# Two-layer token mixer with RWKV, attention, HGRN and product-key experts

A Trainium2 kernel in raw Bass, and a series of changes to it. Each change is traced through the code, then its result is given.

The kernel keeps 768 tokens of width 1024 in SBUF and runs two layers over them, each with normalisation, an RWKV branch, an attention branch, an HGRN branch and a routed expert stage. The sync engine streams weight pieces through a ring of four slots. The tensor engine writes projections and scores to PSUM, and the scalar and vector engines move them out and do most of the elementwise work. In the expert stage the pool gathers rows into eight `GB` slots in two groups of four, the vector engine forms dot products and accumulates the result, and the scalar engine applies `Gelu` in between. Counting semaphores order the engines: each compute engine raises its own step count, named marks turn a step into a threshold, and the expert loops compute thresholds on `expert_steps`, `rows_in`, `ids_staged` and `gelu_done` from the trip index.

## The inputs

The reference program's inputs, by name, type and shape:

~~~text
x: float32 [1, 512, 1024]
c: float32 [1, 1024]
ctx: float32 [1, 256, 1024]
c_ctx: float32 [1024]
ada_w: float32 [2, 1024, 6144]
ada_b: float32 [2, 6144]
w_in: float32 [2, 1024, 3712]
rwkv_conv: float32 [2, 3, 768]
rwkv_w0: float32 [2, 2, 256]
rwkv_w2: float32 [2, 2, 32, 256]
rwkv_a0: float32 [2, 256]
rwkv_a2: float32 [2, 32, 256]
rwkv_g2: float32 [2, 64, 256]
rwkv_k_k: float32 [2, 256]
rwkv_k_a: float32 [2, 256]
rwkv_r_k: float32 [2, 256]
rwkv_ln_w: float32 [2, 256]
rwkv_ln_b: float32 [2, 256]
diff_lambda: float32 [2, 4, 64]
diff_subln_w: float32 [2, 128]
hgrn_lb_logits: float32 [2, 256]
hgrn_norm_w: float32 [2, 64]
w_out: float32 [2, 1024, 1024]
ln1_w: float32 [2, 1024]
ln1_b: float32 [2, 1024]
peer_wq: float32 [2, 1024, 2048]
peer_subkeys: float32 [2, 2, 128, 128]
peer_u: float32 [2, 16384, 1024]
peer_v: float32 [2, 16384, 1024]
ln2_w: float32 [2, 1024]
ln2_b: float32 [2, 1024]
~~~

## The kernel

This version passes the check below. Parts that the changes do not touch are left out, as marked.

~~~python
import math
from contextlib import ExitStack
import numpy as np
import concourse.bass as bass
from concourse import mybir
from concourse.bass import IndirectOffsetOnAxis
ALU = mybir.AluOpType
ACT = mybir.ActivationFunctionType
AX = mybir.AxisListType
F32 = mybir.dt.float32
U32 = mybir.dt.uint32
I32 = mybir.dt.int32
U8 = mybir.dt.uint8
P = 128
DEPTH, D, SEQ, CTX = 2, 1024, 512, 256
KB = D // P
T = CTX + SEQ
NT = T // P
CT = CTX // P
GRID_W, HD = 64, 64
BH = 4
LEVELS = 7
HEADS, NKEYS, TOPK = 8, 128, 16
EXPERTS = NKEYS * NKEYS
ALPHA = (2.0 * DEPTH) ** 0.25
EPS, GN_EPS, MIN_FORGET = 1e-5, 64e-5, 1e-30
LN_SHIFT = 50
SCALE = HD ** -0.5
SLOTS = 4
PIECE = 1024
GSLOTS = 8
GROUP = 4
ITER = HEADS * TOPK // (2 * GROUP)
GSTEP = 2 * GROUP + 1
ARENA = 24500
ADA, RW, AQK, AV, HF, HT, WO, WQ = 48, 7, 8, 4, 6, 4, 8, 16
PIECES = ADA + RW + AQK + AV + HF + HT + WO + WQ
C_CONV, C_A0, C_W0, C_KK, C_KA, C_RK, C_ADAB = 0, 18, 20, 24, 26, 28, 30
NCOL = C_ADAB + 48
R_GNW, R_GNB, R_SUB, R_HN, R_LAM = 0, 256, 512, 640, 704
NROW = 960
K_ID, K_ROT, K_ONES, K_BD, K_COS, K_SIN, K_IOTA = 0, 128, 256, 384, 512, 1024, 1536
K_HSEL, K_HALF, K_INV = 1552, 1554, 1556
NCF = K_INV + 2 * LEVELS * P
B_LEV, B_DIAG, B_STRICT, B_INCL = 0, 2 * LEVELS, 2 * LEVELS + 1, 2 * LEVELS + 3
NCB = B_INCL + 2
def orders():
    return [list(range(NT)), list(range(CT))[::-1] + list(range(CT, NT))[::-1]]
class Steps:
    def __init__(self, eng, sem, marks, chained):
        self.eng, self.sem, self.marks, self.chained, self.n = eng, sem, marks, chained, 0
    def __call__(self, ins, *name):
        self.n += 1
        ins.then_inc(self.sem, 1)
        if name:
            self.marks[name] = (self.sem.name, self.n)
        if self.chained:
            self.eng.wait_ge(self.sem, self.n)
def build(nc, a, marks):
    with ExitStack() as ctx:
        def sb(name, n, dt=F32):
            return ctx.enter_context(nc.sbuf_tensor(name, [P, n], dt))
        def sem(name):
            return ctx.enter_context(nc.semaphore(name))
        X = sb("x_tokens", NT * D)
        XT = sb("u_features", KB * T)
        YT = sb("y_features", KB * T)
        CF = sb("consts", NCF)
        CBW = sb("masks", NCB * P // 4, U32)
        CB = CBW[:].bitcast(U8)
        COL = sb("param_cols", NCOL)
        ROW = sb("param_rows", NROW)
        SW = sb("lora_weights", 512)
        SK = sb("subkeys", 2 * NKEYS)
        WR = sb("weight_ring", SLOTS * PIECE)
        MC = sb("mod_cols", 96)
        CC = sb("cond_cols", 2 * KB)
        ST = sb("stats", 64)
        LAM = sb("lambda", 4)
        LB = sb("lower_bounds", 16)
        AR = sb("arena", ARENA)
        PS = ctx.enter_context(nc.psum_tensor("psum", [P, 4096], F32))
        names = ["tensor_steps", "vector_steps", "scalar_steps", "pool_steps", "piece_used", "consts_loaded",
                 "params_loaded", "x_loaded", "ln_rows_loaded", "stored", "ids_staged", "expert_steps", "gelu_done"]
        SEM = {n: sem(n) for n in names}
        piece_in = [sem(f"piece_in{i}") for i in range(SLOTS)]
        rows_in = [sem(f"rows_in{i}") for i in range(GSLOTS)]
        def at(*name):
            if "real" in marks and name not in marks:
                raise KeyError(name)
            s, n = marks.get(name, ("vector_steps", 1))
            return SEM[s], n
        def bank(b, lo=0, hi=512):
            return PS[:, 512 * b + lo:512 * b + hi]
        def cf(k, n=P):
            return CF[:, k:k + n]
        def mask(i):
            return CB[:, i * P:(i + 1) * P]
        def x_tile(t):
            return X[:, t * D:(t + 1) * D]
        def xt(k, lo=0, hi=T):
            return XT[:, k * T + lo:k * T + hi]
        def yt(k, lo=0, hi=T):
            return YT[:, k * T + lo:k * T + hi]
        def turned(b, t):
            return PS[:, 512 * b + 256 + t * P:512 * b + 256 + (t + 1) * P]
        def rep(ap, n):
            return ap.unsqueeze(1).broadcast_to([P, n, ap.shape[-1]])
        def spread(ap, n):
            return ap.unsqueeze(2).broadcast_to([P, ap.shape[-1], n])
        def split(ap, n):
            return ap.rearrange("p (n c) -> p n c", n=n)
        def runs(ap, lev, second):
            return ap.rearrange("p (n two m) -> p n two m", two=2, m=1 << lev)[:, :, second, :]
        def parity_heads(ap):
            return ap.rearrange("p (n two c) -> p two n c", n=2, two=2)
        def parity_banks(b, c):
            return PS[:, 512 * b:512 * b + 1024].rearrange("p (two n) -> p two n", two=2)[:, :, c:c + 256]\
                .rearrange("p two (n c) -> p two n c", n=2)
        def rep4(ap):
            return ap.unsqueeze(1).unsqueeze(1).broadcast_to([P, 2, 2, ap.shape[-1]])
        def tiles(l):
            return list(range(NT)) if l + 1 < DEPTH else list(range(CT, NT))
        ident = cf(K_ID)
        top = [0]
        def take(n):
            v = AR[:, top[0]:top[0] + n]
            top[0] += n
            assert top[0] <= ARENA, top[0]
            return v
        XN = take(NT * D)
        SQ = take(D)
        BC = [take(D) for _ in range(4)]
        LNR = [take(D) for _ in range(2)]
        top[0] = 0
        RAW = take(7 * T)
        CV = take(6 * T)
# ... lines 138 to 141 left out
        RA = YT[:, 2 * T:4 * T]
        VTM = YT[:, 4 * T:6 * T]
        BON = take(24)
        RM = take(48)
        RO = v_
# ... lines 147 to 151 left out
        QA, KA = take(4 * T), take(4 * T)
        VA = take(NT * 512)
        RT = take(SEQ)
        PA = [[take(T) for _ in range(2)] for _ in range(2)]
        PT_ = [take(T) for _ in range(2)]
        OA = take(NT * 512)
        OS = take(NT * 512)
        AST = take(64)
        top[0] = 0
        HQ = take(2 * T)
        HZ = [take(2 * T) for _ in range(2)]
        HK = [take(2 * T) for _ in range(2)]
        HS = take(2 * T)
        HI, HG, HO = take(2 * T), take(2 * T), take(2 * T)
        HM = take(24)
# ... lines 167 to 169 left out
        QT = take(16 * T)
        SC = take(2048)
        CAND = take(2048)
        OH = take(2048)
        SV, SIF = take(256), take(256)
        SI = take(256).bitcast(U32)
        TOP = take(P)
        CI = take(P).bitcast(U32)
        CIJ = take(2 * P).bitcast(U32)
        CF2 = take(2 * P)
        E0 = take(2 * P)
        GS = take(16)
        GATE = take(NT * P)
        IDX = take(NT * P).bitcast(U32)
        U2 = YT
        GB = [XT[:, i * 2048:(i + 1) * 2048] for i in range(3)] + [AR[:, i * 2048:(i + 1) * 2048] for i in range(5)]
        ACC = AR[:, 5 * 2048:5 * 2048 + D]
        assert 5 * 2048 + D <= 16 * T
        JUNK = SC[:, 0:D]
        G2 = [CAND[:, 0:D], SC[:, D:2 * D]]
        LNR2 = [CAND[:, D:2 * D], OH[:, 0:D]]
        SQ2 = OH[:, D:2 * D]
        DOT, GEL, WGT = SV[:, 0:8], SV[:, 16:24], SV[:, 32:40]
        IDS = SIF[:, 0:8].bitcast(U32)
        DUM = SIF[:, 16:17]
        block = ctx.enter_context(nc.Block())
        @block.sync
        def _(sp):
            sp.dma_start(CF[:], a["cf"]).then_inc(SEM["consts_loaded"], 16)
            sp.dma_start(CBW[:], a["cb"]).then_inc(SEM["consts_loaded"], 16)
            sp.dma_start(CC[:], a["cc"]).then_inc(SEM["consts_loaded"], 16)
            xv = X[:].rearrange("p (t n) -> p t n", t=NT)
            sp.dma_start(xv[:, 0:CT, :], a["ctx"].rearrange("b (t p) n -> p (b t) n", p=P)).then_inc(SEM["x_loaded"], 16)
            sp.dma_start(xv[:, CT:NT, :], a["x"].rearrange("b (t p) n -> p (b t) n", p=P)).then_inc(SEM["x_loaded"], 16)
            total = DEPTH * PIECES
            for j in range(SLOTS):
                sp.dma_start(WR[:, j * PIECE:(j + 1) * PIECE], a["ws"][j]).then_inc(piece_in[j], 16)
            with sp.Fori(1, total // SLOTS) as i:
                for j in range(SLOTS):
                    sp.wait_ge(SEM["piece_used"], i * SLOTS + (j + 1 - SLOTS))
                    sp.dma_start(WR[:, j * PIECE:(j + 1) * PIECE],
                                 a["ws"][bass.ds(i * SLOTS + j, 1)].rearrange("a p n -> p (a n)")).then_inc(piece_in[j], 16)
            for n in range(total // SLOTS * SLOTS, total):
                j = n % SLOTS
                sp.wait_ge(SEM["piece_used"], n + 1 - SLOTS)
                sp.dma_start(WR[:, j * PIECE:(j + 1) * PIECE], a["ws"][n]).then_inc(piece_in[j], 16)
            sp.wait_ge(*at("final", DEPTH - 1, NT - 1))
            sp.dma_start(a["out"].rearrange("b (t p) n -> p (b t) n", p=P), xv[:, CT:NT, :]).then_inc(SEM["stored"], 16)
            sp.wait_ge(SEM["stored"], 16)
        @block.tensor
        def _(pe):
            done = Steps(pe, SEM["tensor_steps"], marks, False)
            piece = [0]
            def mm(o, w, x, first=True, last=True):
                return pe.matmul(o, w, x, start=first, stop=last, skip_group_check=True)
            def piece_ready():
                n = piece[0]
                pe.wait_ge(piece_in[n % SLOTS], 16 * (n // SLOTS + 1))
                return WR[:, (n % SLOTS) * PIECE:(n % SLOTS + 1) * PIECE]
            def piece_done(ins, *name):
                piece[0] += 1
                ins.then_inc(SEM["piece_used"], 1)
                if name:
                    marks[name] = ("piece_used", piece[0])
            def project(l, what, count):
                for c in range(count):
                    w = piece_ready()
                    if c >= 2:
                        pe.wait_ge(*at(what + " copied", l, c - 2))
                    p0 = 2 * (c % 2)
                    for o, lo, hi in ((bank(p0, 256, 512), 0, CTX), (bank(p0 + 1), CTX, T)):
                        for k in range(KB):
                            ins = mm(o, w[:, k * P:(k + 1) * P], xt(k, lo, hi), k == 0, k == KB - 1)
                    piece_done(ins, what + " projected", l, c)
            def project_tokens(what, src, ts, *name):
                for c in range(KB // 2):
                    w = piece_ready()
                    for n, t in enumerate(ts):
                        for k in range(2):
                            ins = mm(bank(n), src(2 * c + k, t * P, (t + 1) * P), w[:, k * 512:(k + 1) * 512],
                                     c == 0 and k == 0, c == KB // 2 - 1 and k == 1)
                    piece_done(ins, *(name if c == KB // 2 - 1 else ()))
            def transpose_x(l, what, ts):
                for k in range(KB):
                    if k >= 3:
                        pe.wait_ge(*at(what + " modulated", l, k - 3))
                    for t in ts:
                        if k == 0:
                            pe.wait_ge(*at(what + " normed", l, t))
                        ins = pe.transpose(turned(2 * (k % 3), t), XN[:, t * D + k * P:t * D + (k + 1) * P], ident)
                    done(ins, what + " turned", l, k)
            def broadcast(l, what, firsts, streams):
                for n, s in enumerate(streams):
                    if n:
                        pe.wait_ge(*at(what + " kept", l, streams[0]))
                    for v, first in enumerate(firsts):
                        for k in range(KB):
                            j = 2 * (first + k) + s
                            ins = mm(bank(2 * v + k // 4, (k % 4) * P, (k % 4 + 1) * P),
                                     MC[:, j:j + 1].broadcast_to([P, P]), ident)
                    done(ins, what + " rows", l, s)
            def by_parity(b, h, c):
                return bank(b + h % 2, c + h // 2 * P, c + (h // 2 + 1) * P)
            def head_rows(h):
                return slice(64 * (h % 2), 64 * (h % 2) + 64)
            def block_cols(h):
                return slice((h // 2) * P, (h // 2 + 1) * P)
            pe.wait_ge(SEM["consts_loaded"], 48)
            for l in range(DEPTH):
                streams = [0, 1] if l + 1 < DEPTH else [0]
# ... lines 280 to 319 left out
                pe.wait_ge(*at("rwkv ready", l))
                pe.wait_ge(*at("rwkv v kept", l))
                for i in range(NT):
                    R = [(d, orders()[d][i], rsets[d], 4 * d) for d in range(2)]
# ... lines 324 to 332 left out
                    for d, t, q, b0 in R:
                        pe.wait_ge(*at("rwkv abk kept", l, i, d))
                        for n, (s, m) in enumerate((("tb", "ta"), ("tk", "ta"), ("tb", "tr"), ("tk", "tr"))):
                            for h in range(4):
# ... lines 337 to 339 left out
                    for lev in range(LEVELS):
                        for d, t, q, b0 in R:
                            if lev == 0:
                                pe.wait_ge(*at("rwkv scores kept", l, i, d))
                            else:
                                pe.wait_ge(*at("rwkv T", l, i, d, lev - 1))
# ... lines 346 to 353 left out
                        for d, t, q, b0 in R:
                            pe.wait_ge(*at("rwkv X", l, i, d, lev))
                            left, right = (0, 1) if d == 0 else (1, 0)
                            for h in range(4):
                                c = slice(h * P, (h + 1) * P)
                                G = ident if lev == 0 else q["G"][:, c]
# ... lines 360 to 372 left out
                    for d, t, q, b0 in R:
                        pe.wait_ge(*at("rwkv W kept", l, i, d))
                        for b in range(2):
                            mm(bank(b0 + 1, b * P, (b + 1) * P), q["w"][:, b * P:(b + 1) * P],
# ... lines 377 to 381 left out
                    for d, t, q, b0 in R:
                        pe.wait_ge(*at("rwkv U kept", l, i, d))
                        for b in range(2):
                            c = slice(b * P, (b + 1) * P)
# ... lines 386 to 417 left out
                pe.wait_ge(*at("rope", l, 7))
                pe.wait_ge(*at("attn v kept", l))
                jobs = [(t, h) for t in tiles(l) for h in range(BH)]
                for n in range(len(jobs) + 1):
# ... lines 422 to 455 left out
                project_tokens("hgrn", xt, range(NT), "hgrn ig", l)
                pe.wait_ge(*at("hgrn ig kept", l))
                pe.wait_ge(*at("hgrn ready", l))
                for i in range(NT):
                    R = [(d, orders()[d][i], hsets[d], 4 * d) for d in range(2)]
                    for d, t, q, b0 in R:
                        if i:
                            pe.wait_ge(*at("hgrn state", l, i - 1, d))
                        pe.wait_ge(*at("hgrn scaled", l, i, d))
                        for b in range(2):
                            ins = pe.transpose(bank(b0, b * P, (b + 1) * P), q["kh"][:, b * P:(b + 1) * P], ident)
                        done(ins, "hgrn k turned", l, i, d)
                    for n in range(LEVELS + 1):
                        for d, t, q, b0 in R:
                            if n >= 2:
                                pe.wait_ge(*at("hgrn placed", l, i, d, n - 2))
                            if n == 0:
                                pe.wait_ge(*at("hgrn k kept", l, i, d))
                            if n == 1:
                                pe.wait_ge(*at("hgrn pairs", l, i, d))
                            for h in range(4):
                                rows = head_rows(h)
                                o = by_parity(b0 + 2 * (n % 2), h, 256)
                                c = (h // 2) * T + t * P
                                if n == 0:
                                    ins = mm(o, HK[d][rows, c:c + P], HQ[rows, c:c + P])
                                else:
                                    f = q["dd"][rows, (n - 1) * 256 + (h // 2) * P:(n - 1) * 256 + (h // 2 + 1) * P]
                                    ins = mm(runs(o, n - 1, 1 - d), f, runs(f, n - 1, 1 - d))
                            done(ins, "hgrn level", l, i, d, n)
                    for d, t, q, b0 in R:
                        pe.wait_ge(*at("hgrn placed", l, i, d, LEVELS))
                        for b in range(2):
                            c = slice(b * P, (b + 1) * P)
                            mm(bank(b0 + 2, b * P, (b + 1) * P), q["ktm"][:, c], HI[:, t * 256 + b * P:t * 256 + (b + 1) * P])
                        for b in range(2):
                            c = slice(b * P, (b + 1) * P)
                            mm(bank(b0 + 1, b * P, (b + 1) * P), q["qh"][:, c], q["s"][:, c], True, False)
                            for h in (2 * b, 2 * b + 1):
                                ins = mm(bank(b0 + 1, h * 64, h * 64 + 64), q["at"][:, h * P:(h + 1) * P],
                                         HI[:, t * 256 + h * 64:t * 256 + h * 64 + 64], False, True)
                        done(ins, "hgrn out", l, i, d)
                pe.wait_ge(*at("hgrn y", l))
# ... lines 499 to 503 left out
                broadcast(l, "gate1", [16], streams)
                pe.wait_ge(*at("gate1 kept", l, streams[-1]))
                for half in range(2):
                    if half:
# ... lines 508 to 510 left out
                broadcast(l, "mod2", [24, 32], streams)
                pe.wait_ge(*at("mod2 kept", l, streams[-1]))
                transpose_x(l, "ln2", tiles(l))
                pe.wait_ge(*at("ln2 modulated", l, KB - 1))
                project(l, "peer", WQ)
                pe.wait_ge(*at("peer copied", l, WQ - 1))
                for n, t in enumerate(tiles(l)):
                    if n:
                        pe.wait_ge(*at("peer scores kept", l, tiles(l)[n - 1]))
                    for j in range(2 * HEADS):
                        ins = mm(bank(j // 4, (j % 4) * P, (j % 4 + 1) * P), QT[:, j * T + t * P:j * T + (t + 1) * P],
                                 SK[:, (j % 2) * P:(j % 2 + 1) * P])
                    done(ins, "peer scores", l, t)
                pe.wait_ge(*at("peer scores kept", l, tiles(l)[-1]))
                broadcast(l, "gate2", [40], streams)
        @block.scalar
        def _(act):
            done = Steps(act, SEM["scalar_steps"], marks, True)
            params = [0]
            def load(dst, src):
                act.dma_start(dst, src).then_inc(SEM["params_loaded"], 16)
                params[0] += 16
            def copy(o, i, *name):
                done(act.activation(o, i, ACT.Copy), *name)
            def pair(b, lo=0):
                return PS[:, 512 * b + 256 + lo:512 * b + 1024]
            def stats(l, what, ts, sq):
                for t in ts:
                    if what != "ln1":
                        act.wait_ge(*at(what + " input", l, t))
                    done(act.activation(sq, x_tile(t), ACT.Copy, accum_out=ST[:, t:t + 1]), what + " sum", l, t)
                for t in ts:
                    act.wait_ge(*at(what + " mean", l, t))
                    done(act.activation(sq, x_tile(t), ACT.Square, bias=ST[:, 8 + t:9 + t],
                                        accum_out=ST[:, 16 + t:17 + t]), what + " squares", l, t)
            def rows_kept(l, what, dsts, streams):
                for s in streams:
                    act.wait_ge(*at(what + " rows", l, s))
                    for n, dst in enumerate(dsts(s)):
                        copy(dst, PS[:, 1024 * n:1024 * n + D])
                    marks[(what + " kept", l, s)] = (SEM["scalar_steps"].name, done.n)
            act.wait_ge(SEM["consts_loaded"], 48)
            done(act.activation(ST[:, 32:48], CC[:], ACT.Sigmoid), "cond sigmoid")
            act.wait_ge(SEM["x_loaded"], 32)
            for l in range(DEPTH):
# ... lines 556 to 586 left out
                for i in range(NT):
                    R = [(d, orders()[d][i], rsets[d], 4 * d) for d in range(2)]
# ... lines 589 to 648 left out
                for i in range(NT):
                    R = [(d, orders()[d][i], hsets[d], 4 * d) for d in range(2)]
# ... lines 651 to 658 left out
                    for d, t, q, b0 in R:
                        act.wait_ge(*at("hgrn k turned", l, i, d))
                        copy(q["ktm"], bank(b0, 0, 256), "hgrn k kept", l, i, d)
                done(act.activation(HS, HG, ACT.Sigmoid), "hgrn g gate", l)
                act.wait_ge(*at("hgrn y turned", l))
# ... lines 664 to 676 left out
                for t in ts:
                    act.wait_ge(*at("peer scores", l, t))
                    if t != ts[0]:
                        act.wait_ge(*at("routed", l, t - 1))
                    copy(SC, PS[:, 0:2048], "peer scores kept", l, t)
                    act.wait_ge(*at("peer centred", l, t))
                    done(act.activation(TOP, TOP, ACT.Exp), "peer exp", l, t)
                act.wait_ge(*at("routed", l, ts[-1]))
                rows_kept(l, "gate2", lambda s: [G2[s]], streams)
                act.dma_start(LNR2[0], a["ln"][l, 2].partition_broadcast(P)).then_inc(SEM["ln_rows_loaded"], 16)
                act.dma_start(LNR2[1], a["ln"][l, 3].partition_broadcast(P)).then_inc(SEM["ln_rows_loaded"], 16)
                for n, t in enumerate(ts):
                    base = (l * NT + n) * ITER
                    with act.Fori(0, ITER) as i:
                        for g in range(2):
                            c = slice(GROUP * g, GROUP * g + GROUP)
                            act.wait_ge(SEM["expert_steps"], (i + base) * (2 * GSTEP) + (g * GSTEP + GROUP))
                            act.activation(GEL[:, c], DOT[:, c], ACT.Gelu).then_inc(SEM["gelu_done"], 1)
                stats(l, "fin", ts, SQ2)
        @block.gpsimd
        def _(pool):
            done = Steps(pool, SEM["pool_steps"], marks, True)
            def rsqrt(ap, *name):
                pool.wait_ge(*at("plus eps", *name))
                done(pool.tensor_tensor(ap, ap, cf(K_HALF, 1).broadcast_to([P, ap.shape[-1]]), ALU.pow), "rsqrt", *name)
            for l in range(DEPTH):
                ts = tiles(l)
                for t in range(NT):
                    rsqrt(ST[:, 16 + t:17 + t], "ln1", l, t)
                rsqrt(bv, "kk", l)
                for i in range(NT):
                    for d in range(2):
                        q = rsets[d]
                        if i == 0:
                            pool.wait_ge(*at("rwkv conv", l))
                        else:
                            pool.wait_ge(*at("rwkv out", l, i - 1, d))
                        done(pool.tensor_copy(split(q["T"], 4), rep(ident, 4)))
                        done(pool.tensor_copy(split(q["G"], 4), rep(ident, 4)), "rwkv TG", l, i, d)
                rsqrt(RM[:, 24:48], "group norm", l)
                rsqrt(AST[:, 32:32 + 4 * len(ts)], "attn norm", l)
                rsqrt(HM, "hgrn norm", l)
                for what in ("mix", "ln2"):
                    for t in ts:
                        rsqrt(ST[:, 16 + t:17 + t], what, l, t)
                for n, t in enumerate(ts):
                    if n == 0:
                        pool.wait_ge(*at("routed", l, ts[-1]))
                        pool.wait_ge(*at("gate2 kept", l, 0))
                    base = (l * NT + n) * ITER
                    with pool.Fori(0, ITER) as i:
                        for g in range(2):
                            c = slice(GROUP * g, GROUP * g + GROUP)
                            pool.wait_ge(SEM["expert_steps"], (i + base) * (2 * GSTEP) + (g - 2) * GSTEP + 2 * GSTEP)
                            pool.tensor_copy(IDS[:, c], IDX[:, bass.ds(i * (2 * GROUP) + (t * P + g * GROUP), GROUP)])\
                                .then_inc(SEM["ids_staged"], 1)
                            pool.wait_ge(SEM["ids_staged"], (i + base) * 2 + (g + 1))
                            pool.tensor_tensor(DUM, ident[:, 0:1], ident[:, 0:1], ALU.mult)
                            for k in range(GROUP):
                                s = g * GROUP + k
                                pool.indirect_dma_start(GB[s], None, a["uv"], IndirectOffsetOnAxis(ap=IDS[:, s:s + 1], axis=0))\
                                    .then_inc(rows_in[s], 16)
                for t in ts:
                    rsqrt(ST[:, 16 + t:17 + t], "fin", l, t)
        @block.vector
        def _(dve):
            done = Steps(dve, SEM["vector_steps"], marks, True)
            def tt(o, x, y, op, *name):
                done(dve.tensor_tensor(o, x, y, op), *name)
            def ts1(o, x, s, op, *name):
                done(dve.tensor_scalar(o, x, s, None, op), *name)
            def ts2(o, x, s, r, op0, op1, *name):
                done(dve.tensor_scalar(o, x, s, r, op0, op1), *name)
            def stt(o, x, s, y, op0, op1, *name):
                done(dve.scalar_tensor_tensor(out=o, in0=x, scalar=s, in1=y, op0=op0, op1=op1), *name)
            def copy(o, x, *name):
                done(dve.tensor_copy(o, x), *name)
            def zero(o, *name):
                done(dve.memset(o, 0.0), *name)
            def rsqrt(ap, scale, eps, *name):
                ts2(ap, ap, scale, eps, ALU.mult, ALU.add, "plus eps", *name)
                dve.wait_ge(*at("rsqrt", *name))
            def normed(l, what, ts, dst):
                for t in ts:
                    dve.wait_ge(*at(what + " sum", l, t))
                    ts1(ST[:, 8 + t:9 + t], ST[:, t:t + 1], -1.0 / D, ALU.mult, what + " mean", l, t)
                for t in ts:
                    dve.wait_ge(*at(what + " squares", l, t))
                    rsqrt(ST[:, 16 + t:17 + t], 1.0 / D, EPS, what, l, t)
                    ts2(dst(t), x_tile(t), ST[:, 8 + t:9 + t], ST[:, 16 + t:17 + t], ALU.add, ALU.mult, what + " normed", l, t)
            def modulated(l, what, ts, sc, sh):
                for k in range(KB):
                    dve.wait_ge(*at(what + " turned", l, k))
                    p = 1024 * (k % 3) + 256
                    for s, lo, hi in ((1, 0, CTX), (0, CTX, T)):
                        if s == 1 and ts[0]:
                            continue
                        c, h = 2 * (sc + k) + s, 2 * (sh + k) + s
                        ts2(xt(k, lo, hi), PS[:, p + lo:p + hi], MC[:, c:c + 1], MC[:, h:h + 1], ALU.mult, ALU.add,
                            what + " modulated", l, k)
            def head_norm(o, m, n, w, scratch, eps, *name):
                tt(scratch, o, o, ALU.mult)
                done(dve.tensor_reduce(m, split(scratch, n), AX.X, ALU.add))
                rsqrt(m, 1.0 / w, eps, *name)
                tt(split(o, n), split(o, n), spread(m, w), ALU.mult)
            dve.wait_ge(*at("cond sigmoid"))
            tt(CC[:], CC[:], ST[:, 32:48], ALU.mult, "cond silu")
            for l in range(DEPTH):
# ... lines 785 to 787 left out
                LV = ROW[:, R_LAM:R_LAM + 256]
# ... lines 789 to 844 left out
                for d in range(2):
                    zero(rsets[d]["s"])
                    for n in ("abT", "akT", "qbT", "qkT"):
                        zero(rsets[d][n])
                dve.wait_ge(*at("rwkv v turned", l))
                zero(RO, "rwkv ready", l)
                for i in range(NT):
                    R = [(d, orders()[d][i], rsets[d], 4 * d) for d in range(2)]
# ... lines 853 to 865 left out
                        sl = lambda ap: split(ap, 2)[:, :, t * P:(t + 1) * P]
                        dve.wait_ge(*at("rwkv decays", l, i, d))
                        tt(split(q["ta"], 2), split(q["ta"], 2), sl(nkk), ALU.mult)
                        tt(split(q["tr"], 2), split(q["tr"], 2), sl(r_), ALU.mult)
                        tt(split(q["tb"], 2), split(q["tk"], 2), sl(bv), ALU.mult)
                        tt(split(q["tk"], 2), split(q["tk"], 2), sl(k_), ALU.mult)
                        tt(split(q["sm"], 2), split(q["s"], 2), spread(q["em"], P), ALU.mult, "rwkv scaled", l, i, d)
                    for d, t, q, b0 in R:
                        for n, (buf, m) in enumerate((("abT", B_STRICT), ("akT", B_STRICT), ("qbT", B_INCL), ("qkT", B_INCL))):
                            dve.wait_ge(*at("rwkv scores", l, i, d, n // 2 * 2 + 1))
                            done(dve.copy_predicated(parity_heads(q[buf]), rep4(mask(m + d)), parity_banks(b0 + n // 2 * 2, n % 2 * 256)),
                                 "rwkv scores kept", l, i, d)
                    for lev in range(LEVELS):
                        for d, t, q, b0 in R:
                            dve.wait_ge(*at("rwkv AT", l, i, d, lev))
                            inv = cf(K_INV + (d * LEVELS + lev) * P)
                            if lev == 0:
                                tt(parity_heads(q["X"]), parity_banks(b0, 0), rep4(inv), ALU.mult, "rwkv X", l, i, d, lev)
                            else:
# ... lines 885 to 921 left out
                for n in range(len(jobs) + 1):
                    if n < len(jobs):
                        keys = T if jobs[n][0] >= CT else CTX
                        c0 = 16 * (n % 2)
                        for m in range(2):
                            dve.wait_ge(*at("attn scores", l, n, m))
                            done(dve.tensor_reduce(AST[:, c0 + m:c0 + m + 1], PS[:, 1024 * m + 256:1024 * m + 256 + keys],
                                                   AX.X, ALU.max))
# ... lines 930 to 966 left out
                for i in range(NT):
                    R = [(d, orders()[d][i], hsets[d], 4 * d) for d in range(2)]
# ... lines 969 to 1025 left out
                tt(HO, HO, HG, ALU.mult, "hgrn y", l)
                dve.wait_ge(*at("gate1 kept", l, 1 if l + 1 < DEPTH else 0))
                for half in range(2):
                    dve.wait_ge(*at("out projected", l, half))
# ... lines 1030 to 1041 left out
                normed(l, "ln2", ts, lambda t: XN[:, t * D:(t + 1) * D])
                dve.wait_ge(*at("mod2 kept", l, 1 if l + 1 < DEPTH else 0))
                dve.wait_ge(*at("out projected", l, 1))
                for t in ts:
# ... lines 1046 to 1051 left out
                for t in ts:
                    dve.wait_ge(*at("peer scores kept", l, t))
                    for j in range(2 * HEADS):
                        s = SC[:, j * P:(j + 1) * P]
# ... lines 1056 to 1077 left out
                        ts1(E0[:, P + h:P + h + 1], TOP[:, h * 16:h * 16 + 1], 1.0, ALU.mult)
                    tt(split(TOP, HEADS), split(TOP, HEADS), spread(E0[:, P:P + HEADS], 16), ALU.subtract, "peer centred", l, t)
                    dve.wait_ge(*at("peer exp", l, t))
                    done(dve.tensor_reduce(GS[:, 0:HEADS], split(TOP, HEADS), AX.X, ALU.add))
                    done(dve.reciprocal(GS[:, 0:HEADS], GS[:, 0:HEADS]))
                    tt(split(GATE[:, t * P:(t + 1) * P], HEADS), split(TOP, HEADS), spread(GS[:, 0:HEADS], 16), ALU.mult,
                       "routed", l, t)
                step = SEM["expert_steps"]
                if l == 0:
                    zero(DOT)
                for n, t in enumerate(ts):
                    base = (l * NT + n) * ITER
                    zero(ACC)
                    u = U2[:, t * D:(t + 1) * D]
                    with dve.Fori(0, ITER) as i:
                        for g in range(2):
                            c0 = g * GROUP
                            first = (i + base) * (2 * GSTEP) + g * GSTEP
                            for k in range(GROUP):
                                s = c0 + k
                                dve.wait_ge(rows_in[s], (i + base) * 16 + 16)
                                if k or True:
                                    dve.wait_ge(step, first + k)
                                dve.tensor_tensor_reduce(out=JUNK, in0=GB[s][:, 0:D], in1=u, scale=1.0, scalar=0.0,
                                                         op0=ALU.mult, op1=ALU.add, accum_out=DOT[:, s:s + 1]).then_inc(step, 1)
                            dve.wait_ge(SEM["gelu_done"], (i + base) * 2 + (g + 1))
                            dve.tensor_tensor(WGT[:, c0:c0 + GROUP], GEL[:, c0:c0 + GROUP],
                                              GATE[:, bass.ds(i * (2 * GROUP) + (t * P + c0), GROUP)], ALU.mult).then_inc(step, 1)
                            for k in range(GROUP):
                                s = c0 + k
                                dve.wait_ge(step, first + (GROUP + 1 + k))
                                dve.scalar_tensor_tensor(out=ACC, in0=GB[s][:, D:2 * D], scalar=WGT[:, s:s + 1], in1=ACC,
                                                         op0=ALU.mult, op1=ALU.add).then_inc(step, 1)
                    dve.wait_ge(step, (base + ITER) * 2 * GSTEP)
                    dve.wait_ge(*at("gate2 kept", l, 0 if l + 1 == DEPTH else 1))
                    tt(ACC, ACC, G2[1 if t < CT else 0], ALU.mult)
                    stt(x_tile(t), x_tile(t), ALPHA, ACC, ALU.mult, ALU.add, "peer mixed", l, t)
                    marks[("fin input", l, t)] = marks[("peer mixed", l, t)]
                normed(l, "fin", ts, x_tile)
                dve.wait_ge(SEM["ln_rows_loaded"], 64 * l + 64)
                for t in ts:
                    tt(x_tile(t), x_tile(t), LNR2[0], ALU.mult)
                    tt(x_tile(t), x_tile(t), LNR2[1], ALU.add, "final", l, t)
def top16(dve, done, s, values, places):
    done(dve.max(values[:, 0:8], s))
    done(dve.max_index(places[:, 0:8], values[:, 0:8], s))
    done(dve.match_replace(s, values[:, 0:8], s, -3.0e38))
    done(dve.max(values[:, 8:16], s))
    done(dve.max_index(places[:, 8:16], values[:, 8:16], s))
def constants():
    f = np.zeros((P, NCF), np.float32)
    p = np.arange(P)
    f[:, K_ID:K_ID + P] = np.eye(P)
    for d in range(P):
        s = d + 16 if d % 32 < 16 else d - 16
        f[s, K_ROT + d] = -1.0 if d % 32 < 16 else 1.0
    f[:, K_ONES:K_ONES + P] = 1.0
    f[:, K_BD:K_BD + P] = (p[:, None] // 64 == p[None, :] // 64)
    n = np.arange(SEQ)
    inv = (10000.0 ** (-2.0 * np.arange(16, dtype=np.float32) / 32.0)).astype(np.float32)
    row, col = (n // GRID_W).astype(np.float32), (n % GRID_W).astype(np.float32)
    ang = np.where((p[:, None] % 64 < 32), row[None, :], col[None, :]).astype(np.float32) * inv[p % 16][:, None]
    f[:, K_COS:K_COS + SEQ] = np.cos(ang)
    f[:, K_SIN:K_SIN + SEQ] = np.sin(ang)
    f[:, K_IOTA:K_IOTA + 16] = np.arange(16)
    f[:, K_HSEL:K_HSEL + 2] = (p[:, None] // 64 == np.arange(2)[None, :])
    f[:, K_HALF] = -0.5
    b = np.zeros((P, NCB, P), np.uint8)
    s, t = p[:, None], p[None, :]
    for lev in range(LEVELS):
        same = ((s ^ t) >> lev) == 1
        b[:, B_LEV + lev] = same & (s < t)
        b[:, B_LEV + LEVELS + lev] = same & (s > t)
        f[:, K_INV + lev * P:K_INV + (lev + 1) * P] = same & (s > t)
        f[:, K_INV + (LEVELS + lev) * P:K_INV + (LEVELS + lev + 1) * P] = same & (s < t)
    b[:, B_DIAG] = s == t
    b[:, B_STRICT], b[:, B_STRICT + 1] = s < t, s > t
    b[:, B_INCL], b[:, B_INCL + 1] = s <= t, s >= t
    return f, b.reshape(P, NCB * P).view(np.uint32)
def feature_pieces(w):
    return w.reshape(KB, P, -1, P).transpose(2, 1, 0, 3).reshape(-1, P, PIECE)
def token_pieces(w):
    return w.reshape(KB // 2, 2, P, 512).transpose(0, 2, 1, 3).reshape(-1, P, PIECE)
def kernel(**inputs):
    import concourse.bacc as bacc
    from concourse.bass_utils import run_bass_kernel_spmd
    g = {k: np.asarray(v) for k, v in inputs.items()}
    pieces, cols, rows, sw, ln = [], [], [], [], []
    def column(v):
        return v.reshape(-1, P).T
    for l in range(DEPTH):
        w = g["w_in"][l]
        wo = g["w_out"][l]
        pieces += [feature_pieces(g["ada_w"][l]), feature_pieces(w[:, 0:1920][:, 0:896]),
                   feature_pieces(w[:, 896:1920]), token_pieces(w[:, 1920:2432]), feature_pieces(w[:, 2432:3200]),
                   token_pieces(w[:, 3200:3712]), token_pieces(wo[:, 0:512]), token_pieces(wo[:, 512:1024]),
                   feature_pieces(g["peer_wq"][l])]
        cols.append(np.concatenate(
            [column(g["rwkv_conv"][l, j]) for j in range(3)] + [column(g["rwkv_a0"][l])]
            + [column(g["rwkv_w0"][l, d]) for d in range(2)]
            + [column(g[n][l]) for n in ("rwkv_k_k", "rwkv_k_a", "rwkv_r_k", "ada_b")], axis=1))
        rows.append(np.concatenate([g["rwkv_ln_w"][l], g["rwkv_ln_b"][l], g["diff_subln_w"][l], g["hgrn_norm_w"][l],
                                    g["diff_lambda"][l].reshape(-1)]))
        s = np.zeros((P, 512), np.float32)
        s[0:32, 0:256], s[0:32, 256:512] = g["rwkv_w2"][l, 0], g["rwkv_w2"][l, 1]
        s[32:64, 0:256], s[64:128, 0:256] = g["rwkv_a2"][l], g["rwkv_g2"][l]
        sw.append(s)
        ln.append(np.stack([g["ln1_w"][l], g["ln1_b"][l], g["ln2_w"][l], g["ln2_b"][l]]))
    cf, cb = constants()
    arrays = {
        "x": g["x"], "ctx": g["ctx"],
        "cc": np.stack([column(g["c"][0]), column(g["c_ctx"])], axis=2).reshape(P, 2 * KB),
        "cf": cf, "cb": cb, "ws": np.concatenate(pieces), "cols": np.stack(cols), "rows": np.stack(rows),
        "sw": np.stack(sw), "ln": np.stack(ln),
        "sk": g["peer_subkeys"].transpose(0, 3, 1, 2).reshape(DEPTH, P, 2 * NKEYS),
        "lb": np.concatenate([column(g["hgrn_lb_logits"][l]) for l in range(DEPTH)], axis=1),
        "uv": np.concatenate([g["peer_u"], g["peer_v"]], axis=2).reshape(DEPTH * EXPERTS, 2 * D),
# ... lines 1195 to 1197 left out
    for last in range(2):
        nc = bacc.Bacc("TRN2", target_bir_lowering=False, num_devices=1)
        args = {k: nc.dram_tensor(f"in_{k}", v.shape, mybir.dt.from_np(v.dtype), kind="ExternalInput").ap()
                for k, v in arrays.items()}
        args["out"] = nc.dram_tensor("out_x", (1, SEQ, D), F32, kind="ExternalOutput").ap()
# ... lines 1203 to 1208 left out
~~~

## The check

Each version is built for the chip and then run in the instruction-level simulator with its race detector on. The run must end, and the outputs must be finite and agree with the reference within bounds. A version can fail by a data race (a PSUM bank conflict among them), a semaphore race, a deadlock, NaN or inf, wrong values, a read of memory that it has not written, or a refusal by the build. The simulator fills memory that was never written with NaN and refuses most reads of bytes that still belong to an earlier tile.

## Change 1, to the kernel above

~~~diff
--- before.py
+++ after.py
@@ -1084,7 +1084,7 @@
                        "routed", l, t)
                 step = SEM["expert_steps"]
                 if l == 0:
-                    zero(DOT)
+                    dve.sem_inc(step, GSTEP)
                 for n, t in enumerate(ts):
                     base = (l * NT + n) * ITER
                     zero(ACC)
~~~

The first layer's memset of `DOT` is replaced by a `sem_inc` of `GSTEP` on `expert_steps`, with all waits on that semaphore left as printed. Two things are to be checked: whether the scalar engine's wait before `Gelu` still implies that its columns of `DOT` have been written, and whether the pool's wait still implies that the last reads of `GB[s]` are over before the next gather.

One group adds `GSTEP` = 9 to `expert_steps`: four dot products, one weight product, four accumulations. The scalar engine waits for `(i + base) * (2 * GSTEP) + (g * GSTEP + GROUP)`, which is 4 in the first group. `dve.sem_inc(step, GSTEP)` alone makes the count 9, so `Gelu` may read `DOT[:, 0:4]` before any dot product. The `tensor_tensor_reduce` with `k == 0` writes `DOT[:, 0:1]`. It waits for `first + k` = 0 and for `rows_in[0]`, which leads back through the pool to `("gate2 kept", l, 0)`, a scalar copy ahead of the `Gelu`. Nothing orders this write after that read, so the two race on `DOT`.

The pool's threshold is 18(i + base) + 9g. Less the extra 9, it leaves the count at the end of group `g` one iteration earlier, after the last reads of `GB[s]`. By count this place holds.

The vector engine's own waits are also nine steps early, so `WGT` can be read stale as a scalar. Those instructions follow the `k == 0` write, so `DOT` is met first.

Verdict: it fails with a data race.

Result: the version failed with a data race.

~~~text
RaceCondition: Single-core race (core 0)
WRITE(arena) without proper synchronization with prior op READ(arena) which is Activation instruction #374, but this WRITE is only synchronized with Activation instructions through #370.
Prior Instruction I-10118 : ACT Activation wait:S[expert_steps]>=R[Activation_tmp_10115] out=[dt.float32@arena_set+18448:[[24500, 128], [1, 4]]] in=[dt.float32@arena_set+18432:[[24500, 128], [1, 4]], 0, 1, 0] func=ActivationFunctionType.Gelu  update:S[gelu_done]++1
[cut]
~~~

## Change 2, to the kernel above

~~~diff
--- before.py
+++ after.py
@@ -66,8 +66,7 @@
         XT = sb("u_features", KB * T)
         YT = sb("y_features", KB * T)
         CF = sb("consts", NCF)
-        CBW = sb("masks", NCB * P // 4, U32)
-        CB = CBW[:].bitcast(U8)
+        CB = sb("masks", NCB * P, U8)
         COL = sb("param_cols", NCOL)
         ROW = sb("param_rows", NROW)
         SW = sb("lora_weights", 512)
@@ -196,7 +195,7 @@
         @block.sync
         def _(sp):
             sp.dma_start(CF[:], a["cf"]).then_inc(SEM["consts_loaded"], 16)
-            sp.dma_start(CBW[:], a["cb"]).then_inc(SEM["consts_loaded"], 16)
+            sp.dma_start(CB[:], a["cb"]).then_inc(SEM["consts_loaded"], 16)
             sp.dma_start(CC[:], a["cc"]).then_inc(SEM["consts_loaded"], 16)
             xv = X[:].rearrange("p (t n) -> p t n", t=NT)
             sp.dma_start(xv[:, 0:CT, :], a["ctx"].rearrange("b (t p) n -> p (b t) n", p=P)).then_inc(SEM["x_loaded"], 16)
@@ -469,8 +468,6 @@
                         for d, t, q, b0 in R:
                             if n >= 2:
                                 pe.wait_ge(*at("hgrn placed", l, i, d, n - 2))
-                            if n == 0:
-                                pe.wait_ge(*at("hgrn k kept", l, i, d))
                             if n == 1:
                                 pe.wait_ge(*at("hgrn pairs", l, i, d))
                             for h in range(4):
@@ -485,6 +482,7 @@
                             done(ins, "hgrn level", l, i, d, n)
                     for d, t, q, b0 in R:
                         pe.wait_ge(*at("hgrn placed", l, i, d, LEVELS))
+                        pe.wait_ge(*at("hgrn k kept", l, i, d))
                         for b in range(2):
                             c = slice(b * P, (b + 1) * P)
                             mm(bank(b0 + 2, b * P, (b + 1) * P), q["ktm"][:, c], HI[:, t * 256 + b * P:t * 256 + (b + 1) * P])
@@ -872,7 +870,7 @@
                         tt(split(q["sm"], 2), split(q["s"], 2), spread(q["em"], P), ALU.mult, "rwkv scaled", l, i, d)
                     for d, t, q, b0 in R:
                         for n, (buf, m) in enumerate((("abT", B_STRICT), ("akT", B_STRICT), ("qbT", B_INCL), ("qkT", B_INCL))):
-                            dve.wait_ge(*at("rwkv scores", l, i, d, n // 2 * 2 + 1))
+                            dve.wait_ge(*at("rwkv scores", l, i, d, n))
                             done(dve.copy_predicated(parity_heads(q[buf]), rep4(mask(m + d)), parity_banks(b0 + n // 2 * 2, n % 2 * 256)),
                                  "rwkv scores kept", l, i, d)
                     for lev in range(LEVELS):
@@ -1153,7 +1151,7 @@
     b[:, B_DIAG] = s == t
     b[:, B_STRICT], b[:, B_STRICT + 1] = s < t, s > t
     b[:, B_INCL], b[:, B_INCL + 1] = s <= t, s >= t
-    return f, b.reshape(P, NCB * P).view(np.uint32)
+    return f, b.reshape(P, NCB * P)
 def feature_pieces(w):
     return w.reshape(KB, P, -1, P).transpose(2, 1, 0, 3).reshape(-1, P, PIECE)
 def token_pieces(w):
~~~

The masks become a `U8` tensor, the tensor engine's "hgrn k kept" wait moves after the level loop, and each "rwkv scores" wait names its own `n`. Two things are to be checked: whether the `n == 0` matmuls into bank `b0` stay clear of the scalar copy from `bank(b0, 0, 256)`, and whether each `copy_predicated` stays clear of the next score's writes to its banks.

Behind "hgrn k turned" the scalar engine copies `bank(b0, 0, 256)`. At `n == 0`, `by_parity(b0 + 2 * (n % 2), h, 256)` sends heads 0 and 2 to columns 256:512 of that same bank. For `d` = 1 the tensor engine's remaining earlier waits, "hgrn state" and "hgrn scaled", precede the transposes themselves, so they cannot cover the copy. This place is open, a second fault. The RWKV loop stands before the HGRN loop in the layer, so the next place is met first.

Each `copy_predicated` reads `parity_banks(b0 + n // 2 * 2, n % 2 * 256)`, so scores 0 and 1 lie in columns 0:256 and 256:512 of the same two banks. Waiting for `n // 2 * 2 + 1` held read 0 until score 1 was complete. Now read 0 waits for score 0 only. The tensor engine's wait on "rwkv scores kept" comes at `lev == 0`, after all four scores, so score 1 may be writing bank `b0` during the read. With `d` = 0 that is bank 0. Disjoint columns do not help: the Trainium skill's page "PSUM — Partial Sum Buffer" calls a TensorE write and a VectorE read in one bank and quadrant a collision.

Verdict: it fails with a data race.

Result: the version failed with a data race.

~~~text
PsumBankConflict: PSUM bank conflict (core 0): DVE READ(psum) and the earlier PE WRITE(psum) both use PSUM bank 0, partitions 0-31, and nothing orders them: the earlier instruction is PE instruction #603 and engine DVE is only synchronized with PE instructions through #600. Two engines may not access one 2048-byte PSUM bank within the same 32-partition quadrant at the same time, reads included and whether or not their bytes overlap (here partitions 0-127 on PE and 0-127 on DVE): the bank is one single-ported RAM per partition and the hardware does not arbitrate. On trn2 the NEFF runs to completion and NRT reports TRAINIUM_NC_ERROR_TYPE_PSUM_COLLISION (NRT_EXEC_COMPLETED_WITH_ERR, code 1004), a colliding read can return corrupted data and a colliding Activation or DVE write is mostly dropped; measured for every pairing of a PE write, an Activation read or write and a DVE read or write in one block, clean across quadrants and across banks. Order the two with a semaphore wait, or put them on different banks. (neuron-cc's scheduler fences such pairs, in a pass concourse does not run; Tile serializes the accesses to each PSUM bank.)
[cut]
~~~

## Change 3, to the kernel above

~~~diff
--- before.py
+++ after.py
@@ -66,8 +66,7 @@
         XT = sb("u_features", KB * T)
         YT = sb("y_features", KB * T)
         CF = sb("consts", NCF)
-        CBW = sb("masks", NCB * P // 4, U32)
-        CB = CBW[:].bitcast(U8)
+        CB = sb("masks", NCB * P, U8)
         COL = sb("param_cols", NCOL)
         ROW = sb("param_rows", NROW)
         SW = sb("lora_weights", 512)
@@ -196,7 +195,7 @@
         @block.sync
         def _(sp):
             sp.dma_start(CF[:], a["cf"]).then_inc(SEM["consts_loaded"], 16)
-            sp.dma_start(CBW[:], a["cb"]).then_inc(SEM["consts_loaded"], 16)
+            sp.dma_start(CB[:], a["cb"]).then_inc(SEM["consts_loaded"], 16)
             sp.dma_start(CC[:], a["cc"]).then_inc(SEM["consts_loaded"], 16)
             xv = X[:].rearrange("p (t n) -> p t n", t=NT)
             sp.dma_start(xv[:, 0:CT, :], a["ctx"].rearrange("b (t p) n -> p (b t) n", p=P)).then_inc(SEM["x_loaded"], 16)
@@ -475,7 +474,7 @@
                                 pe.wait_ge(*at("hgrn pairs", l, i, d))
                             for h in range(4):
                                 rows = head_rows(h)
-                                o = by_parity(b0 + 2 * (n % 2), h, 256)
+                                o = bank(b0 + 1 + n % 3, h * P, (h + 1) * P)
                                 c = (h // 2) * T + t * P
                                 if n == 0:
                                     ins = mm(o, HK[d][rows, c:c + P], HQ[rows, c:c + P])
@@ -485,6 +484,7 @@
                             done(ins, "hgrn level", l, i, d, n)
                     for d, t, q, b0 in R:
                         pe.wait_ge(*at("hgrn placed", l, i, d, LEVELS))
+                        pe.wait_ge(*at("hgrn k kept", l, i, d))
                         for b in range(2):
                             c = slice(b * P, (b + 1) * P)
                             mm(bank(b0 + 2, b * P, (b + 1) * P), q["ktm"][:, c], HI[:, t * 256 + b * P:t * 256 + (b + 1) * P])
@@ -1153,7 +1153,7 @@
     b[:, B_DIAG] = s == t
     b[:, B_STRICT], b[:, B_STRICT + 1] = s < t, s > t
     b[:, B_INCL], b[:, B_INCL + 1] = s <= t, s >= t
-    return f, b.reshape(P, NCB * P).view(np.uint32)
+    return f, b.reshape(P, NCB * P)
 def feature_pieces(w):
     return w.reshape(KB, P, -1, P).transpose(2, 1, 0, 3).reshape(-1, P, PIECE)
 def token_pieces(w):
~~~

The masks become a `U8` tensor, "hgrn level" outputs move to `bank(b0 + 1 + n % 3, ...)` with all heads in one bank, and a "hgrn k kept" wait is added. Two things are to be checked: whether the vector reads behind "hgrn placed" take each level from where it is now written, and whether heads on different `head_rows(h)` can write that one bank without colliding.

In the kernel it starts from, `by_parity(b0 + 2 * (n % 2), h, 256)` puts heads 0 and 2 in one bank and heads 1 and 3 in the next, columns 256:512. The new line puts four heads in columns 0:512 of one bank out of `b0 + 1` to `b0 + 3`, so bank `b0` receives no level. The diff holds no line of the vector block, so the reads stay where the levels used to lie. That is a second fault, reached only after "hgrn level" is signalled.

At `n == 0`, head 0 multiplies `HK[d][rows, c:c + P]` on partitions 0:64 and head 1 on 64:128. These are two row tiles of the array. Both write 128 partitions by 128 columns of bank `b0 + 1`, at 0:128 and 128:256, and no wait stands between them.

The Trainium skill's page "TensorE: Matmul & The Clock Gate" has row tiles running concurrently, and "PSUM — Partial Sum Buffer" makes two such writes to one bank and quadrant a collision, raised at four or more fp32 columns. For `d` = 0 heads 0 and 1 collide in bank 1, before level 0 is signalled.

Verdict: it fails with a data race.

Result: the version failed with a data race.

~~~text
PsumBankConflict: PSUM bank conflict (core 0): PE WRITE(psum) and the earlier PE WRITE(psum) both use PSUM bank 1, partitions 0-31, and nothing orders them: the earlier instruction is PE instruction #2823 and engine PE is only synchronized with PE instructions through #2820. PSUM collision: two Tensor Engine matmuls from different row tiles (stationary operands at SBUF partitions 0 and 64, tiling mode 64x128) write the same PSUM bank quadrant (partitions 0-127 and 0-127) without ordering. The PE array runs different row tiles of one tiling mode concurrently; on trn2 this is NRT error 1004 (PSUM_COLLISION) at 4 or more fp32 columns per matmul and silently wrong sums at 1-2 columns. Order the two with a semaphore wait, or put them on different banks. (neuron-cc's scheduler fences such pairs, in a pass concourse does not run; Tile serializes the accesses to each PSUM bank.)
[cut]
~~~
